# A change to a kernel

A Trainium2 kernel in Tile. Each change is traced through the code before it is run; then its result is given, and at the end why.

## The inputs

From the reference program:

~~~python
D_MODEL = 1024
BATCH = 1
SEQ = 256
DEPTH = 1
MEM_LEN = 256
NSA_HEADS = 8
NSA_GROUPS = 2
NSA_HPG = NSA_HEADS // NSA_GROUPS
NSA_DH = D_MODEL // 16
NSA_WIDTH = NSA_HEADS * NSA_DH
KV_WIDTH = NSA_GROUPS * NSA_DH
CMP_LEN = 32
CMP_STRIDE = 16
SEL_BLOCK = 64
SEL_TOP = 16
WINDOW = 512
NSA_QBLOCK = 64
CONV_WIDTH = D_MODEL // 2
CONV_K = 31
GLA_HEADS = 4
GLA_DK = D_MODEL // 16
GLA_DV = D_MODEL // 8
GLA_RANK = 16
GLA_TAU = 16.0
GLA_CHUNK = 64
REL_BUCKETS = 32
REL_MAX_DIST = 128
XA_HEADS = 4
XA_DH = D_MODEL // XA_HEADS
N_EXPERTS = 32
TOP_K = 4
D_EXPERT = D_MODEL
SWIGLU_ALPHA = 1.702
SWIGLU_LIMIT = 7.0
MOE_BLOCK = 128
N_BRANCH = 3
BRANCH_WIDTH = D_MODEL // 2
DEEPNORM_ALPHA = (2 * DEPTH) ** 0.25
DEEPNORM_BETA = (8 * DEPTH) ** -0.25
IN_SIZES = (NSA_WIDTH, 6 * KV_WIDTH, 3 * NSA_HEADS, 2 * CONV_WIDTH,
            GLA_HEADS * GLA_DK, GLA_HEADS * GLA_DK, GLA_HEADS * GLA_DV, GLA_RANK,
            GLA_HEADS * GLA_DV, N_BRANCH * D_MODEL)
~~~

The reference program's inputs, by name, type and shape:

~~~text
x: float32 [1, 256, 1024]
mem: float32 [1, 256, 1024]
rel_bias: float32 [32, 8]
w_in: float32 [1, 1024, 6952]
cmp_pe: float32 [1, 2, 32, 64]
cmp_w1: float32 [1, 2, 32, 64, 64]
cmp_b1: float32 [1, 2, 64]
cmp_w2: float32 [1, 2, 64, 64]
conv_w: float32 [1, 31, 512]
conv_b: float32 [1, 512]
conv_norm_g: float32 [1, 512]
conv_norm_b: float32 [1, 512]
gla_gate_w: float32 [1, 16, 256]
gla_gate_b: float32 [1, 256]
gla_norm_g: float32 [1, 128]
w_branch: float32 [1, 3, 512, 1024]
w_out: float32 [1, 1024, 1024]
xa_wq: float32 [1, 1024, 1024]
xa_wkv: float32 [1, 1024, 2048]
xa_wo: float32 [1, 1024, 1024]
router_w: float32 [1, 1024, 32]
router_b: float32 [1, 32]
expert_w_gu: float32 [1, 32, 1024, 2048]
expert_b_gu: float32 [1, 32, 2048]
expert_w_down: float32 [1, 32, 1024, 1024]
expert_b_down: float32 [1, 32, 1024]
norm_g: float32 [1, 3, 1024]
norm_b: float32 [1, 3, 1024]
~~~

## The kernel

This version passes the check below. Parts that the changes do not touch are left out, as marked.

~~~python
import math
from contextlib import ExitStack
import numpy as np
import concourse.bass as bass
import concourse.tile as tile
from concourse import mybir
import concourse._compat as _compat
def _warn_once_fixed(msg, *args, **kwargs):
    kwargs.pop("level", None)
_compat.warn_once_per_call_stack = _warn_once_fixed
_compat.log.warn_once_per_call_stack = _warn_once_fixed
try:
# ... lines 13 to 25 left out
P = 128
S = 256
D = 1024
E = 32
CAP = 64
# ... lines 31 to 44 left out
        self.tiles = tiles
# ... lines 46 to 49 left out
class Front:
    def __init__(self, tc, I):
        self.tc, self.nc, self.I = tc, tc.nc, I
        self.after, self.ahead, self.quick, self.pooled = [], [], 1, 0
# ... lines 54 to 72 left out
        at = 0
# ... lines 74 to 90 left out
        with self.tc.high_priority(offset=PRIO):
# ... lines 92 to 158 left out
    def consts(self, cst, keep):
        nc, I = self.nc, self.I
# ... lines 161 to 166 left out
        nc.gpsimd.affine_select(out=self.ident[:], in_=self.ones[:], pattern=[[-1, P]], compare_op=ALU.is_equal,
                                fill=0.0, base=0, channel_multiplier=1)
# ... lines 169 to 189 left out
    def rel_table(self, pool):
        nc, I = self.nc, self.I
# ... lines 192 to 197 left out
        nc.gpsimd.dma_start(oh, I['onehot'])
# ... lines 199 to 213 left out
        nc, I = self.nc, self.I
# ... lines 215 to 227 left out
    def conv_in(self, pool):
        nc, I = self.nc, self.I
# ... lines 230 to 234 left out
        for i in range(2):
            first = self.gate(sg[:, 2 * i:2 * i + 2, :], gb[i][:].rearrange("p (m t) -> p m t", m=2))
# ... lines 237 to 239 left out
        self.cu, self.first = u, first
    def conv_out(self, pool):
# ... lines 242 to 255 left out
        def end():
# ... lines 257 to 277 left out
            for m in range(4):
                nc.scalar.activation(y[:, m, :], y[:, m, :], AF.Identity, scale=cp[:, m, 32:33], bias=cp[:, m, 33:34])
# ... lines 280 to 288 left out
        nc, I = self.nc, self.I
# ... lines 290 to 309 left out
    def misc_in(self, keep, pool):
        nc, I = self.nc, self.I
# ... lines 312 to 318 left out
        with self.tc.issue_after(self.first.ins):
# ... lines 320 to 346 left out
        nc.scalar.activation(az[:], az[:], AF.Ln, bias=self.ones[:, 0:1])
# ... lines 348 to 353 left out
    def gla(self, pool, opool):
        nc, I = self.nc, self.I
        lm = pool.tile([P, 6, 64], I32, name="lm")
        nc.gpsimd.dma_start(lm[:], I['levels'])
        at = pool.tile([P, 2, 4, P], F32, name="gat")
# ... lines 359 to 365 left out
        for lev in range(-1, 8):
            if lev < 0:
                L = R = None
            else:
                hw = 1 << lev
                halves = lambda a: (lambda v: (v[:, :, 0, :], v[:, :, 1, :]))(
# ... lines 372 to 374 left out
                (bl, br), (dl, dr), (xl, xr) = halves(B), halves(dd[:]), halves(xx[:])
                ql, qr = halves(q)
                kl, kr = halves(k)
# ... lines 378 to 448 left out
        nc, I = self.nc, self.I
# ... lines 450 to 507 left out
    def nsa(self, pool, opool, wide):
# ... lines 509 to 512 left out
        def weights(t, br, g):
# ... lines 514 to 519 left out
            for i0 in range(0, 4, hb):
# ... lines 521 to 524 left out
                bias = wide[:, g * 4 + i0:g * 4 + i0 + hb, :]
                bias = bias[:, :, off:off + 225:16] if br == 0 else bias[:, :, off:off + nk]
                nc.vector.tensor_add(s[:, i0:i0 + hb, 0:nk],
                                     b[:].rearrange("p (i k) -> p i k", k=st)[:, 0:hb, 0:nk], bias)
# ... lines 529 to 533 left out
            for i in range(4):
                nc.scalar.activation(s[:, i, 0:nk], s[:, i, 0:nk], AF.Exp, bias=mx[:, i:i + 1], accum_out=cf[:, i:i + 1])
# ... lines 536 to 567 left out
        acc, before, pts = {}, [], []
# ... lines 569 to 584 left out
    def merge(self, pool, merged, br, o, first, last, mh, ml):
        nc, I = self.nc, self.I
        for half in range(2):
# ... lines 588 to 592 left out
            for i in range(2):
# ... lines 594 to 596 left out
                if first:
# ... lines 598 to 631 left out
    def mem_in(self, m):
        mem = self.ring.tile([P, 2, D], F32, name="w")
# ... lines 634 to 640 left out
    def queries(self, xo, q):
        for c in range(2):
            self.four(q[:, 4 * c:4 * c + 4, :], self.projT(self.I['xa_wq'], c * 512, xo), scale=1.0 / 16)
    def values(self, m, v, c):
        b = self.projN(self.I['xa_wkv'], D + c * 512, m)
        for t in range(2):
            self.copy(v[:, t, c * 512:c * 512 + 512], b[t][:])
    def weights(self, pool, q, kT, pr):
        nc = self.nc
        for t in range(2):
# ... lines 651 to 654 left out
            for h2 in range(2):
# ... lines 656 to 663 left out
                for hh in range(2):
                    h = h2 * 2 + hh
                    nc.scalar.activation(p[:, h, :], b[:, hh * S:hh * S + S], AF.Exp, bias=mx[:, h:h + 1],
# ... lines 667 to 684 left out
    def mixed(self, xo, v, pt):
        nc = self.nc
        oh, ol = xo
# ... lines 688 to 694 left out
class Moe:
    def __init__(self, f):
        self.f, self.nc, self.tc, self.I = f, f.nc, f.tc, f.I
    def prepare(self, cst, pool):
        nc, I, f = self.nc, self.I, self.f
# ... lines 700 to 719 left out
        nc.gpsimd.affine_select(out=tri[:], in_=ones[:], pattern=[[1, P]], compare_op=ALU.is_gt, fill=0.0, base=0,
# ... lines 721 to 726 left out
        nc.gpsimd.iota(self.io[:], pattern=[[1, P]], base=1, channel_multiplier=0, allow_small_or_imprecise_dtypes=True)
# ... lines 728 to 739 left out
    def route(self, cst, wk, w, o, into, enter, r, x2h, row):
# ... lines 741 to 761 left out
        def high(t, c):
            nc.scalar.activation(x2h[:, t, cols(c)], r[:, t, cols(c)], AF.Identity, scale=rs(t), bias=shift(t))
# ... lines 764 to 781 left out
        base = wk.tile([P, 2, E], F32, name="base")
        def moved(t):
            nc.vector.tensor_scalar_mul(base[:, t, :], self.rc[:, 0, :], shift(t))
            nc.vector.tensor_add(base[:, t, :], base[:, t, :], self.rc[:, 1, :])
        def largest(t):
            v = lg[:, t, 0:E]
            nc.vector.scalar_tensor_tensor(v, lb[t][:, 0:E], rs(t), base[:, t, :], op0=ALU.mult, op1=ALU.add)
# ... lines 789 to 797 left out
        def between(bank):
# ... lines 799 to 804 left out
        banks = f.out_proj(w, o, enter, {(0, 0): lambda b: rows(0, 0, b), (0, 1): first_rows, (1, 0): between}, into)
# ... lines 806 to 810 left out
        for c in range(2):
            high(1, c)
            nc.scalar.activation(r[:, 1, cols(c)], r[:, 1, cols(c)], AF.Identity, scale=rs(1), bias=shift(1))
# ... lines 814 to 823 left out
        for t in range(2):
            nc.scalar.activation(G[:, t, :], lg[:, t, 0:E], AF.Exp, bias=nm[:, t:t + 1])
# ... lines 826 to 845 left out
    def residual(self, gb, x2):
        nc, f = self.nc, self.f
        for i in range(2):
            dg = self.tile("xno", [P, D])
# ... lines 850 to 871 left out
    def load(self, e, last=False):
        W = {}
        for k in range(8):
            w = self.ring_of()
            self.nc.sync.dma_start(w[:].rearrange("p a b -> p (a b)"), self.I['expert_w_gu'][e, k * P:k * P + P, :])
            W[k] = w[:].rearrange("p a b -> p (a b)")
        for k in (0, 2, 1, 3):
# ... lines 879 to 881 left out
            for a, z in ((0, 1), (1, 2)) if last and k == 3 else ((0, 2),):
                self.nc.sync.dma_start(v[:, a * D:z * D].rearrange("p (j d) -> p j d", j=z - a), rows(a, z))
            for i in range(2):
                W[8 + 2 * k + i] = v[:, i * D:i * D + D]
        return W
    def biases(self, pool):
        nc, I = self.nc, self.I
        self.own = pool
        self.bt = self.tile("ye", [P, 2, 512])
# ... lines 891 to 893 left out
    def setup(self, cst):
        nc, f, t = self.nc, self.f, self.bt
        self.bd = self.tile("xno", [P, D])
# ... lines 897 to 905 left out
    def tile(self, name, shape, dt=F32, bufs=1):
        return (self.own if name == "ye" else self.wk).tile(shape, dt, name=name, bufs=bufs)
    def halves(self, name, n):
        v = self.tile(name, [P, 2, n], F32R)
        return [v[:, t, :] for t in range(2)]
    def onehot(self, pe, parts):
        for t in range(2):
            for e, base, n, c in parts:
                self.nc.vector.tensor_scalar(pe[t][:, c:c + n], self.io[:, 0:n], float(base), self.posm[:, t, e:e + 1],
                                             op0=ALU.add, op1=ALU.is_equal)
        return pe
    def take(self, pe, xn, c):
        b = self.pm.tile([P, 512], F32, name="m")
        n, s = pe[0].shape[1], slice(c * 512, c * 512 + 512)
        for i, (x, t) in enumerate(((self.x2h, 0), (self.x2l, 0), (self.x2h, 1), (self.x2l, 1))):
            self.nc.tensor.matmul(b[0:n, :], pe[t], x[:, t, s], start=(i == 0), stop=(i == 3))
        self.f.copy(xn[0:n, s], b[0:n, :])
    def turn(self, xn, xT, half):
        b = self.pm.tile([P, 512], F32, name="m")
        n = xT.shape[2]
        for i in range(4):
            d = half * 4 + i
            self.f.transpose(b[:, i * n:i * n + n], xn[0:n, d * P:d * P + P])
        for i in range(4):
            self.scaled(xT[:, half * 4 + i, :], b[:, i * n:i * n + n], half * 4 + i, half)
    def scaled(self, out, in_, d, on_dve):
# ... lines 932 to 934 left out
        else:
            self.nc.scalar.activation(out, in_, AF.Identity, scale=g, bias=t)
    def gather_T(self, pe, xT, xT1, j):
# ... lines 938 to 942 left out
        for v in range(2):
            d = 2 * j + v
            self.scaled(xT[:, d, :], b[:, v * S:v * S + P], d, v)
            self.scaled(xT1[:, d, :], b[:, v * S + P:v * S + S], d, v)
    def gather(self, pe, xn, xT):
        for c in range(2):
            self.take(pe, xn, c)
        for half in range(2):
            self.turn(xn, xT, half)
# ... lines 952 to 963 left out
    def gates_of(self, e, pe, w):
        return self.gates_T(self.gates(pe, [(e, 0, c, w) for c in range(0, P, w)], "xTo"), self.tile("pgTo", [P, 2, P]))
    def places(self, blocks):
        return [self.gu() if w == CAP else self.pm.tile([P, 512], F32, name="m") for _, w in blocks]
    def gu(self):
        return [self.pgu.tile([P, 512], F32, name=name) for name in "gu"]
    def up(self, e, W, blocks, gus, between=(), lag=0):
        nc = self.nc
        at = 4
# ... lines 973 to 975 left out
        if blocks[-1][1] != CAP:
# ... lines 977 to 979 left out
        def part(gu, xT, w, k):
            for c in range(4):
                h, j = c % 2, c // 2
                dst = gu[j][w * h:w * h + w, :] if w == CAP else gu[w * c:w * c + w, :]
                nc.tensor.matmul(dst, xT[:, k, :], W[k][:, c * 512:c * 512 + 512], start=(k == 0),
                                 stop=(k == 7 and at != 7), skip_group_check=True)
        def bias(gu, w):
            for j in range(2):
                if w == CAP:
                    nc.tensor.matmul(gu[j][:], pick, self.bg[:, j, :], start=False, stop=(at == 7), skip_group_check=True)
                else:
                    nc.tensor.matmul(gu[:], picks[:, P + 64 - 64 * j:2 * P + 64 - 64 * j], self.bg[:, j, :],
                                     start=False, stop=(at == 7 and j == 1), skip_group_check=True)
        for step in range(8 + lag):
            now = [(gu, xT, w, step - lag * i) for i, (gu, (xT, w)) in enumerate(zip(gus, blocks))]
            for gu, xT, w, k in now:
                if 0 <= k < 8:
                    part(gu, xT, w, k)
            for gu, xT, w, k in now:
                if k == at:
                    bias(gu, w)
            for when, fn in between:
# ... lines 1002 to 1004 left out
    def act(self, gu, w, uc):
        nc = self.nc
        n = 2 * w
        g, u = gu if w == CAP else (gu[0:64, :], gu[64:128, :])
        gc = self.tile("gc", [P, 512])
        sg = self.row(4)
        hs = [slice(0, 256), slice(256, 512)]
        def clip_g(s):
            nc.vector.tensor_scalar_min(gc[0:n, s], g[:, s], 7.0)
            nc.scalar.activation(sg[0:n, s], gc[0:n, s], AF.Sigmoid, scale=1.702)
        def clip_u(s):
            nc.vector.tensor_scalar(uc[0:n, s], u[:, s], 7.0, -7.0, op0=ALU.min, op1=ALU.max)
        def prod(s):
            nc.vector.tensor_mul(gc[0:n, s], gc[0:n, s], sg[0:n, s])
            nc.vector.scalar_tensor_tensor(uc[0:n, s], uc[0:n, s], 1.0, gc[0:n, s], op0=ALU.add, op1=ALU.mult)
        clip_g(hs[0])
        clip_u(hs[0])
        clip_g(hs[1])
        prod(hs[0])
        clip_u(hs[1])
        prod(hs[1])
        return uc
    def pick(self, e):
        pk = self.wk.tile([P, 64], F32, name="pk")
        self.nc.vector.tensor_scalar_mul(pk[:], self.half[:, 32:96], self.sel[:, e:e + 1])
        return pk
    def rows_up(self, W, xT, gu, pk, between=()):
        nc = self.nc
        for k in range(8):
            for c in range(4):
                nc.tensor.matmul(gu[32 * c:32 * c + 32, :], xT[:, k, :], W[k][:, c * 512:c * 512 + 512], start=(k == 0),
                                 stop=(k == 7), skip_group_check=True)
            if k == 4:
                for j in range(2):
                    nc.tensor.matmul(gu[64 * j:64 * j + 64, :], pk[:], self.bg[:, j, :].bitcast(F32), start=False, stop=False,
                                     skip_group_check=True)
            for when, fn in between:
                if when == k:
                    fn()
    def rows_down(self, W, uc, r, between=()):
        nc = self.nc
        hT = self.hT_of(uc, 32)
        pd = self.pm.tile([P, 512], F32, name="m")
        self.down(W, [(hT, 32, pd)], between)
        ye = self.ye[r:r + 32]
        for c in range(2):
            self.f.copy(ye[:, c, :], pd[64 * c + 32:64 * c + 64, :])
        for c in range(2):
            nc.vector.tensor_add(ye[:, c, :], ye[:, c, :], pd[64 * c:64 * c + 32, :])
    def hT_of(self, uc, w):
# ... lines 1055 to 1058 left out
        for i in range(2):
            for j in (2 * i, 2 * i + 1):
                f.transpose(b[:, j * n:j * n + n], uc[0:n, j * P:j * P + P])
            src = b[:, 2 * i * n:(2 * i + 2) * n].rearrange("p (j s) -> p j s", j=2)
            if i:
                nc.vector.tensor_copy(hT[:, 2 * i:2 * i + 2, 0:n], src)
            else:
                f.copy(hT[:, 2 * i:2 * i + 2, 0:n], src)
        return hT
    def down(self, W, blocks, between=()):
        ks = (0, 1, 4, 5, 2, 3, 6, 7)
        for i, k in enumerate(ks):
            h, j = k // 4, k % 4
            for hT, w, pd in blocks:
                for c in range(2):
                    p0 = 64 * c + (0 if w == CAP else 32 * (i % 2))
                    self.nc.tensor.matmul(pd[p0:p0 + w, :], hT[:, j, h * w:h * w + w], W[8 + k][:, c * 512:c * 512 + 512],
                                          start=(i < P // (2 * w)), stop=(i >= 8 - P // (2 * w)), skip_group_check=True)
            for at, fn in between:
                if at == i:
                    fn()
    def combine(self, pgT, ye, alone=False, last=False):
        for t in range(2):
            for c in range(2):
                rows, v = (slice(64 * c, 64 * c + 64), 0) if alone else (slice(0, P), c)
                self.nc.tensor.matmul(self.y[t][c][:], pgT[rows, t, :], ye[rows, v, :], start=False, stop=last,
                                      skip_group_check=True)
    def block_up(self, e, W, xT, w):
        blocks = [(xT, w)]
        gu = self.up(e, W, blocks, self.places(blocks))[0]
        return self.act(gu, w, self.tile("uc", [P, 512], bufs=2))
    def block_down(self, e, W, pe, uc, w, name="xno"):
        pgT = self.gates_of(e, pe, w)
        pd = self.pm.tile([P, 512], F32, name="m")
        self.down(W, [(self.hT_of(uc, w), w, pd)])
        ye = self.tile(name, [P, D])
        self.f.copy(ye[:, 0:512], pd[:])
        self.combine(pgT, ye[:].rearrange("p (c d) -> p c d", c=2), True)
    def run(self, out, split):
        nc, tc, f = self.nc, self.tc, self.f
        compute = [ENG.PE, ENG.Activation, ENG.DVE]
        order = [(i + FIRST) % E for i in range(E)]
        def slots_from(e):
            pe = self.halves("pe", P)
            parts = [(order[e + i], 0, CAP, i * CAP) for i in range(2)]
            gates = [(order[e + i], i * CAP, i * CAP, CAP) for i in range(2)]
            return self.onehot(pe, parts), gates
        def gates_all():
            b = self.pm.tile([P, 512], F32, name="m")
            for t in range(2):
                f.transpose(b[0:E, t * P:t * P + P], self.G[:, t, :])
            nc.vector.tensor_copy(GT, b[0:E, 0:S])
        def bias(t):
            for h in range(2):
                nc.tensor.matmul(self.y[t][h][:], GT[:, t * P:t * P + P], self.bd[0:E, h * 512:h * 512 + 512],
                                 start=False, stop=False, skip_group_check=True)
        def busy():
            b = self.pm.tile([P, 512], F32, name="m")
            for _ in range(8):
                nc.tensor.matmul(b[:], self.x2h[:, 0, 0:P], self.x2h[:, 0, 0:512], start=True, stop=True)
        GT = self.tile("pgTo", [P, 2, P])[0:E, 0:2, :].rearrange("e t p -> e (t p)")
        xT = self.wk.tile([P, 8, P], F32, name="xT0", tag="xn")
        xT1 = self.tile("xT", [P, 8, P])
        pe = [self.wk.tile([P, S], F32R, name="pe0", tag=tag, bufs=n)[:] for tag, n in (("pe", 1), ("pgT", 2))]
        zero = self.wk.tile([1, P], F32R, name="zero", tag="pg")
        nc.vector.tensor_scalar_mul(zero[:], self.io[0:1, :], 0.0)
        for t in range(2):
            nc.vector.tensor_tensor(out=pe[t].rearrange("p (e s) -> p e s", e=4), in0=self.io[:, None, 0:CAP].to_broadcast([P, 4, CAP]),
                                    in1=self.posm[:, t, FIRST:FIRST + 4, None].to_broadcast([P, 4, CAP]), op=ALU.is_equal)
        self.gate()
        self.cnt = self.mcst.tile([1, E + 1], I32, name="cnt")
        nc.vector.tensor_copy(self.cnt[:, 0:E], self.cf[:])
        nc.vector.tensor_reduce(self.cnt[:, E:E + 1], self.cf[:], axis=AX.X, op=ALU.max)
        xT2 = xT, xT1
        self.gather_T(pe, *xT2, 0)
        for t in range(2):
            for c in range(2):
                nc.tensor.matmul(self.y[t][c][:], zero[:], self.x2h[0:1, t, c * 512:c * 512 + 512], start=True, stop=False,
                                 skip_group_check=True)
        split()
        parts = [(order[e], e * CAP, e * CAP, CAP) for e in range(2)]
        pe0 = pe
        done, counts = None, {}
        def count(e):
# ... lines 1143 to 1150 stand in the diff
                gb, x2 = (self.ring_of(True)[:].rearrange("p a b -> p (a b)").rearrange("p (t d) -> p t d", t=2) for _ in range(2))
                self.residual(gb, x2)
            x = order[e]
            W = self.load(x, e == E - 1)
            first, end, lead = e == 0, e == E - 1, e % 2 == 0
            c = 0 if lead else CAP
            ahead = not lead and not end
            hooks, pk = [], self.pick(x)
            n = counts.pop(e)
            if lead:
                pg = self.gates(pe, parts)
                pgT = self.tile("pgT", [P, 2, P], bufs=2)
                hooks.append((5, lambda: self.gates_T(pg, pgT)))
            if ahead:
                pe1, parts1 = slots_from(e + 1)
                if e > 1:
                    xn1 = self.tile("xn", [P, D])
            if first:
                for j, at in ((1, 0), (2, 2), (3, 4)):
                    hooks.append((at, lambda j=j: self.gather_T(pe0, *xT2, j)))
                hooks.append((5, gates_all))
            if e in (MID + 2, MID + 4):
                self.add(x2, (e - MID) // 2 - 1)
                if e == MID + 2:
                    for i, name in enumerate(('norm_g', 'norm_b')):
                        nc.gpsimd.dma_start(x2[i:i + 1, 0, :], self.I[name][2:3, :])
            if e == MID + 6:
                self.last_rows(gb, x2[0:2, 0, :])
# ... lines 1179 to 1188 stand in the diff
                if ahead and e > 1:
                    for h in range(2):
                        self.take(pe1, xn1, h)
                if done:
                    self.combine(*done)
            def turns():
# ... lines 1195 to 1226 stand in the diff
                engines = compute + [ENG.SP]
                most = nc.values_load(self.cnt[0:1, E:E + 1], engines=engines, min_val=0, max_val=S)
            if not lead:
                done = pgT, self.ye[:]
            if ahead:
                pe, parts = pe1, parts1
                xT = xT1
        self.combine(*done, last=True)
        with tc.If(most > 96, label="rest"):
# ... lines 1236 to 1241 stand in the diff
        return xTo
    def remainder(self, e, engines):
        n = self.nc.values_load(self.cnt[0:1, e:e + 1], engines=engines, min_val=0, max_val=S)
        with self.tc.If(n > 96):
            W = self.load(e)
            for base in (96, 160, 224):
                w = min(CAP, S - base)
                pe = self.onehot([v[:, 0:w] for v in self.halves("pe", P)], [(e, base, w, 0)])
                xT = self.tile("xT", [P, 8, P])[:, :, 0:w]
                self.gather(pe, self.tile("xn", [P, D]), xT)
                self.block_down(e, W, pe, self.block_up(e, W, xT, w), w)
    def finish(self, gb, o, out):
        nc, f, y = self.nc, self.f, self.y
        mv = self.tile("mv", [P, 2, 4])
        mean, rs, shift = (lambda t, i=i: mv[:, t, i:i + 1] for i in (0, 2, 3))
        part = lambda t, a, z: y[t][a // 512][:, a % 512:a % 512 + z - a]
        def shifted(t):
            nc.vector.scalar_tensor_tensor(shift(t), mean(t), -1.0, rs(t), op0=ALU.mult, op1=ALU.mult)
        for t in range(2):
            st = self.tile("st", [P, 2, 6], bufs=2)
            for c in range(2):
                nc.vector.bn_stats(st[:, c, :], y[t][c][:])
                if t and not c:
                    shifted(0)
            nc.vector.bn_aggr(mv[:, t, 0:2], st[:])
            f.rpow(self.wk, rs(t), mv[:, t, 1:2], 1e-5, 1)
        for own, t, a, z in FIN:
            s, v = slice(a, z), o[:, t, a:z]
            if own:
                nc.vector.scalar_tensor_tensor(v, part(t, a, z), mean(t), gb[:, 0, s], op0=ALU.subtract, op1=ALU.mult)
                nc.vector.scalar_tensor_tensor(v, v, rs(t), gb[:, 1, s], op0=ALU.mult, op1=ALU.add)
            else:
                if t:
                    shifted(1)
                nc.scalar.activation(v, part(t, a, z), AF.Identity, scale=rs(t), bias=shift(t))
                for i, op in enumerate((ALU.mult, ALU.add)):
                    nc.gpsimd.tensor_tensor(out=v, in0=v, in1=gb[:, i, s], op=op)
        for t, a, z in FIO:
            nc.sync.dma_start(out[t * P:t * P + P, a:z], o[:, t, a:z])
def hybrid_layer(tc, I, out):
    nc = tc.nc
    f = Front(tc, I)
    with ExitStack() as top:
        cst = top.enter_context(tc.tile_pool(name="cst", bufs=1))
        f.ring = top.enter_context(tc.tile_pool(name="ring", bufs=R0, side="right"))
        f.dram = top.enter_context(tc.tile_pool(name="dram", bufs=1, space=DRAM))
        front = ExitStack()
        f.ps_s = front.enter_context(tc.tile_pool(name="ps_s", bufs=4, space=PSUM, side="right"))
        psb = ExitStack()
        f.ps_b = psb.enter_context(tc.tile_pool(name="ps_b", bufs=4, space=PSUM))
        f.wsp = front.enter_context(tc.tile_pool(name="wsp", bufs=2))
        mix = ExitStack()
        keep = mix.enter_context(tc.tile_pool(name="keep", bufs=1))
        f.consts(cst, keep)
        xn = f.ring.tile([P, 2, D], F32, name="w")
        xv = I['x'].rearrange("(t p) d -> p t d", p=P)
        for c in range(2):
            for t in range(2):
                nc.sync.dma_start(xn[:, t, c * 512:c * 512 + 512], xv[:, t, c * 512:c * 512 + 512])
            if c == 0:
                f.ahead = [f.fetch(I['w_in'], 0, GATE0, 512, parts=4)]
        with tc.high_priority(offset=2 * PRIO):
            f.x = f.to_T(xn, 8, keep, "x")
        f.after = [f.x[0][0:1, k, 0:4, None] for k in (7, 3)]
        outs = mix.enter_context(tc.tile_pool(name="outs", bufs=2))
        mgp = mix.enter_context(tc.tile_pool(name="mgp", bufs=2))
        conv, glas = ExitStack(), ExitStack()
        nsa1 = mix.enter_context(tc.tile_pool(name="nsa1", bufs=1))
        glap = glas.enter_context(tc.tile_pool(name="glap", bufs=1))
        convp = conv.enter_context(tc.tile_pool(name="convp", bufs=1, side="right"))
        f.conv_in(convp)
        rows3 = keep.tile([19, P], F32, name="rows3")
        nc.sync.dma_start(rows3[0:2, :], I['gla_gate_b'].rearrange("a (m p) -> (a m) p", p=P))
        nc.sync.dma_start(rows3[2:3, :], I['cmp_b1'].rearrange("k d -> (k d)")[None, :])
        for i, name in enumerate(('norm_g', 'norm_b')):
            nc.sync.dma_start(rows3[3 + 8 * i:11 + 8 * i, :], I[name][1, :].rearrange("(k p) -> k p", p=P))
        f.rowc = cst.tile([P, 19], F32, name="rowc")
        b = f.bank()
        with tc.issue_after(f.last.ins):
            f.transpose(b[:, 0:19], rows3[:])
# ... lines 1322 to 1337 left out
        with tc.high_priority(offset=2 * PRIO):
# ... lines 1339 to 1356 left out
        with tc.tile_pool(name="resp", bufs=1, reuse_waits="tile") as rp:
            gb = rp.tile([P, 2, D], F32, name="gb")
            f.bcast_rows(gb[:, 0, :], I['norm_g'][0:1, :])
            f.bcast_rows(gb[:, 1, :], I['norm_b'][0:1, :])
            res = rp.tile([P, 2, D], F32, name="res")
# ... lines 1362 to 1378 left out
        xo = eight(region("xoh", F32R)), eight(region("xol", F32R))
        xap = xa.enter_context(tc.tile_pool(name="xap", bufs=1, reuse_waits="tile"))
        f.four(kT[:, 0:4, :], k0)
        f.to_T(x1, 8, into=xo)
        f.four(kT[:, 4:8, :], f.keys(1, mem))
        f.queries(xo, q)
# ... lines 1385 to 1391 left out
        f.mixed(xo, v, pt)
        x2h = x2pool.tile([P, 2048], F32R, name="w")[:].rearrange("p (t d) -> p t d", t=2)
        manual = lambda: top.enter_context(tc.manual_schedule())
        with tc.tile_pool(name="rtp", bufs=1, reuse_waits="tile") as rtp:
            moe.route(cst, rtp, I['xa_wo'], xo, last, manual, x1, x2h, row)
# ... lines 1397 to 1406 left out
        moe.wk = wk = mo.enter_context(tc.tile_pool(name="wk", bufs=1, reuse_waits="tile"))
        moe.pgu = mo.enter_context(tc.tile_pool(name="pgu", bufs=1, space=PSUM, side="right", reuse_waits="tile"))
        moe.pm = mo.enter_context(tc.tile_pool(name="pm", bufs=2, space=PSUM, side="right", reuse_waits="tile"))
# ... lines 1410 to 1431 left out
def _constants():
# ... lines 1433 to 1439 left out
    onehot = (np.arange(33)[:, None] == bucket[None, :]).astype(np.float32)
# ... lines 1441 to 1446 left out
    return {'onehot': onehot, 'levels': levels}
# ... lines 1448 to 1458 left out
def kernel(**inputs):
# ... lines 1460 to 1467 left out
    out = nc.dram_tensor("out_0_dram", (1, S, D), F32, kind="ExternalOutput").ap()
# ... lines 1469 to 1472 left out
~~~

## The check

Each version is built for the chip and then run in the instruction-level simulator with its race detector on. The run must end, and the outputs must be finite and agree with the reference within bounds. A version can fail by a data race, a semaphore race, a deadlock, NaN or inf, wrong values, a read of memory that it has not written, or a refusal by the build. The simulator fills memory that was never written with NaN and refuses most reads of bytes that still belong to an earlier tile. Tile gives a tile its slot at its first write; tiles of one tag take their slots in the order in which the code first writes them, while other ready work may be reordered; a deadlock over slots is found when the kernel is built. The race detector takes semaphore waits and drains, with what follows from them, as order. Queue order serves between TensorE's matmuls and transposes, except in the row-tile case below; on another engine it does not order a compute instruction's write after an earlier compute instruction's read, whatever the distance. It also counts as data races, when nothing orders them, two engines on one PSUM bank and 32-partition quadrant, reads included; two matmuls from different row tiles of one tiling mode into one bank and quadrant; and two Pool instructions in which different Q7 cores both read or both write the same 16 partitions, the cores being counted from each operand's start partition. A wait on an engine's compute instruction covers its earlier compute instructions. Most reads of SBUF or PSUM bytes last written under another tensor's name are refused, padding included.

## Change 1, to the kernel above

~~~diff
--- before.py
+++ after.py
@@ -1143,8 +1143,6 @@
             counts[e] = nc.values_load(self.cnt[0:1, order[e]:order[e] + 1], engines=compute, min_val=0, max_val=S)
         def soon(label):
             tc.mark_branch_hint_location(label, "LikelyTaken", engines=[ENG.PE])
-        self.ye = self.tile("ye", [P, 2, 512])
-        nc.gpsimd.memset(self.ye[:], 0.0)
         count(0)
         for e in range(E):
             if e == MID:
@@ -1179,10 +1177,6 @@
             if not end:
                 count(e + 1)
             bank, other = self.gu()
-            self.rows_up(W, xT[:, :, c:c + 32], bank, pk, hooks)
-            if first:
-                for t in range(2):
-                    bias(t)
             following = "rest" if end else f"more{e + 1}"
             product = lambda gu: self.act(gu, 32, self.tile("uc", [P, 512], bufs=2))
             def middle():
@@ -1195,32 +1189,53 @@
                 if ahead and e > 1:
                     return [(4, lambda: self.turn(xn1, xT1, 0)), (6, lambda: self.turn(xn1, xT1, 1))]
                 return []
-            def few():
+            def upper(gu, i, between=()):
+                self.rows_up(W, xT[:, :, c + 32 * i:c + 32 * i + 32], gu, pk, between)
+            if first:
+                with tc.If(n > 32):
+                    self.early(x, W, 32)
+                    with tc.If(n > CAP):
+                        self.early(x, W, CAP)
+                upper(bank, 0, hooks)
+                for t in range(2):
+                    bias(t)
                 soon(following)
+                self.ye = self.tile("ye", [P, 2, 512])
+                nc.vector.memset(self.ye[:], 0.0)
                 uc = product(bank)
                 middle()
                 self.rows_down(W, uc, c, turns())
-            def more(third):
-                uc = product(bank)
-                if third:
+            else:
+                with tc.If(n > 32, label=f"more{e}") as some:
+                    soon(f"most{e}")
+                    upper(bank, 0, hooks)
                     peo = self.onehot(self.halves("peo", 32), [(x, CAP, 32, 0)])
-                self.rows_up(W, xT[:, :, c + 32:c + 64], other, pk)
-                uc2 = product(other)
-                middle()
-                if not third:
+                    uc = product(bank)
+                    upper(other, 1)
+                    uc2 = product(other)
+                    with tc.If(n > CAP, label=f"most{e}") as many:
+                        xo, xTo = self.tile("xno", [P, D]), self.tile("xTo", [P, 8, 32])
+                        for h in range(2):
+                            self.take(peo, xo, h)
+                        middle()
+                        for h in range(2):
+                            self.turn(xo, xTo, h)
+                        self.rows_up(W, xTo, bank, pk)
+                        self.rows_down(W, uc, c, turns())
+                        rest = self.act(bank, 32, self.tile("xno", [P, D])[:, 0:512])
+                        self.rows_down(W, uc2, c + 32)
+                        self.block_down(x, W, peo, rest, 32)
+                    with many.Else():
+                        soon(following)
+                        middle()
+                        self.rows_down(W, uc, c, turns())
+                        self.rows_down(W, uc2, c + 32)
+                with some.Else():
                     soon(following)
-                self.rows_down(W, uc, c, turns())
-                self.rows_down(W, uc2, c + 32)
-                if third:
-                    rest = self.block_up(x, W, self.over_take(peo), 32)
-                    self.block_down(x, W, peo, rest, 32)
-            with tc.If(n > 32, label=f"more{e}") as some:
-                with tc.If(n > CAP) as many:
-                    more(True)
-                with many.Else():
-                    more(False)
-            with some.Else():
-                few()
+                    upper(bank, 0, hooks)
+                    uc = product(bank)
+                    middle()
+                    self.rows_down(W, uc, c, turns())
             if done and lead:
                 done = None
             if end:
@@ -1236,6 +1251,10 @@
             for e in range(E):
                 self.remainder(e, engines)
         self.finish(gb, x2, out)
+    def early(self, e, W, base):
+        peo = self.onehot(self.halves("peo", 32), [(e, base, 32, 0)])
+        rest = self.block_up(e, W, self.over_take(peo, "ye"), 32)
+        self.block_down(e, W, peo, rest, 32, "ye")
     def over_take(self, peo, name="xno"):
         xo, xTo = self.tile(name, [P, D]), self.tile("xTo", [P, 8, 32])
         self.gather(peo, xo, xTo)
~~~

### Trace

1. The hunks, in order.
- Hunk 1 removes the `self.ye` tile (tag "ye", pool `self.own`, one slot, [P,2,512] fp32) and its Pool memset from before the loop.
- Hunk 2 removes the common `rows_up(..., bank, pk, hooks)` and the `bias(t)` matmuls from before the branch.
- Hunk 3 adds `upper`. Expert 0 now runs `early` under two Ifs, then a straight path in which `self.ye` is created and zeroed on DVE. The other experts get nested Ifs with `upper(bank, 0, hooks)` in each arm. The third block reuses `bank`. Tags touched include peo, xno, xTo, uc, g, u, m.
- Hunk 4 adds `early`, which takes `xo` and the result tile from tag "ye", [P,1024] fp32.

2. Size of tag "ye". `bt` is [P,2,512] × 4 B = 4096 B. The new [P,D] tiles are 1024 × 4 = 4096 B, so the slot does not grow. Its users in code order are `bt`, `xo` (base 32), ye (base 32), `xo` (base 64), ye (base 64), `self.ye`. Each `xo` is last read by `turn`, before `block_down` writes the next tile. Each result tile is last read by `combine(..., True)` inside the If. One slot is enough provided `bt` is finished in `setup`, whose lines are left out.

3. Zeroing `self.ye`. `nc.vector.memset(self.ye[:], 0.0)` is its first write and covers all 128 partitions. It comes before `rows_down(W, uc, c, ...)`, which writes rows 0:32. `combine` reads all 128 rows at e=2. Rows 32:64 stay zero for expert 0, so the gate columns for slots 32..63 add nothing and `early(x, W, 32)` is not counted twice. Expert 1 writes rows 64:96, and rows 96:128 when n > 32. For later pairs, stale finite rows meet gate columns of empty slots, which are zero. That holds for slots 32..63 whenever n ≤ 32.

4. What `early` reads at e=0. `peo` is written by `onehot` on both halves, all 32 columns. `take` reads `x2h` and `x2l`, with `split()` already issued. `places` with w=32 takes an "m" bank, so the live g and u tiles are untouched. `combine` uses `start=False` on `y`, after the `zero` matmuls with `start=True` set the bits over all four banks. The Trainium skill, page "PSUM — Partial Sum Buffer", states that such a matmul adds where the bit is set. `bias(t)` follows later, and the order of additions does not matter. In alone mode `ye[rows, 0, :]` reads columns 0:512, which `copy(ye[:, 0:512], pd[:])` fills on all partitions.

5. Tag "pgTo" at e=0. `run` creates `GT = self.tile("pgTo", [P, 2, P])` with bufs=1 before the loop. Its first write is in `gates_all`, hooked at k=5 of `upper(bank, 0, hooks)`. `early` reaches `gates_of`, which creates another "pgTo" tile. Does `GT` hold the slot that this tile needs?
- A slot is given at the first write. The write order is: early's tile (base 32), early's tile (base 64), then `GT`.
- Early's tiles are last read by `combine` inside the If, so the slot is free again before `gates_all`.
- `GT` is then read by `bias(t)`, and is done before any later `block_down`.

The suspicion closes on the position of the Ifs ahead of `upper`. The same argument covers `bank, other = self.gu()`, which are created before the If and written after it. At e=0 `other` is never written.

6. Tiles live across the early If.
- `pg = self.gates(pe, parts)` is made before the If and read by the k=5 hook after it. `gates_of` passes "xTo", while the lead call passes none. That points to a separate tag, but the body of `gates` is left out.
- Tag "xTo" inside `early`: `xTo` is read by `up`, then the gate tile is written in `block_down`. These uses are sequential.
- Tag "m", two slots: `take` ×2, `turn` ×2, the `places` bank, the bank of `gates_T`, `pd`, and the bank of `hT_of`. `pd` is first written in `down`, after the `hT_of` bank. At most two are live.

7. Hooks now traced twice. For lead e ≥ 2 the hook is `gates_T(pg, pgT)`, traced in both arms of `some`. `pgT` is created outside, first written inside either arm, and read outside by `combine` two experts later. With `bufs=2`, at e=2 the pair-0 tile is read in `middle()` while the new tile takes slot 1. At e=4 slot 0 is free, since its last read was at e=2. At e=30 the count is the same. Each arm writes the tile once. `bank` is likewise first written in both arms. How the builder assigns a slot for a first write in two arms is not shown. The earlier code had that shape for `other` and `xn1`, though that alone does not settle it.

8. The `many` arm, tag "xno" with one slot. `xo` is written by `take` and read by `turn`. `rest` is then written by `act`, and `block_down` creates ye under "xno". Does ye wait on `rest` while `rest` waits on ye? `rest` is last read by the transposes in `hT_of(uc, w)`. These come before `down` and before `copy(ye[:, 0:512], pd[:])`, so there is no cycle. `bd`, also "xno", is finished by `bias` at e=0, and `early` avoids that tag by using "ye". `residual`'s `dg` is used before the If of `MID`.

9. Tag "uc", two slots. `uc` and `uc2` are both live until their `rows_down`. The third product goes to "xno", so no third slot is requested. `act` writes `uc[0:64, 0:512]`, which is the range `hT_of` reads for n=64.

10. Reuse of `bank` for the third block. `rows_up(W, xTo, bank, pk)` overwrites the tile that `product(bank)` read on DVE. This is a write after read on one tile, and Tile places the wait. At k=0, four `start=True` matmuls each clear the bits of their own quadrant 32c. The bias matmul at k=4 adds on set bits. `pk` selects expert x as before. `xTo` is [P,8,32], fully written by two `turn` calls. `turn(xn1, xT1, ·)` at down steps 4 and 6 overwrites xT only after both `upper` calls have read columns c..c+64.

11. Neighbours. The DVE memset has no input and writes SBUF from partition 0. Removing the Pool memset removes no wait that another access relied on. `take(peo, ...)` writes `b[0:32]` and is copied by one engine. Labels: `soon(f"most{e}")` sits in the arm that contains the If of that label. `more1` still exists, and `more0` is no longer named anywhere.

12. Weighing. No printed line gives a slot cycle, an unwritten read or a double count. The riskiest new access is `early`'s write to the single "pgTo" slot while `GT` exists. It is closed by `gates_all` running only inside `upper(bank, 0, hooks)`, after the Ifs. The remaining doubt lies in unprinted lines (`gates`, `gates_T`, `setup`) and in how the builder handles tiles first written inside branches. The forecast is a pass.

Verdict before the run: it passes the check (chance of passing: 66 in 100).

### Result

The version passed the check. It also gave the right result on a Trainium2 chip.

## Why change 1 passed

A near version deadlocked:

~~~text
DeadlockException: Deadlock detected!
Tile uc_5235 (needed by I-5240, InstTensorScalarPtr from kernel.py::1016) is waiting for a slot of tag 'uc' (without tag= or offset=, a tile's tag is its name) of pool 'wk' (bufs=2); all of that tag's slots are held by uc_5079, uc_5126.
If the tiles on a line above must be live at the same time, raise bufs= for their tag or give some of them another tag.
  line 1488, in kernel: with _tile.TileContext(nc) as tc:
~~~

From that version to this one:

~~~diff
--- before.py
+++ after.py
@@ -1223,5 +1223,5 @@
                         self.rows_up(W, xTo, bank, pk)
                         self.rows_down(W, uc, c, turns())
-                        rest = product(bank)
+                        rest = self.act(bank, 32, self.tile("xno", [P, D])[:, 0:512])
                         self.rows_down(W, uc2, c + 32)
                         self.block_down(x, W, peo, rest, 32)
~~~

The tightest place is tag "uc" in the `many` arm. `product` allocates `self.tile("uc", [P, 512], bufs=2)`. `uc = product(bank)` and `uc2 = product(other)` fill both slots before the arm starts. The third block's product is issued after `rows_down(W, uc, c, turns())` and before `rows_down(W, uc2, c + 32)`.

The line that keeps it right is `rest = self.act(bank, 32, self.tile("xno", [P, D])[:, 0:512])`. It takes the single "xno" slot, whose holder `xo` is created in the same arm and last read by `turn`. `rest` is last read by the transposes of `hT_of`, before `block_down` copies into the next "xno" tile.

The near version has `rest = product(bank)`. The message says `uc_5235` waits for a slot of tag 'uc' (bufs=2) held by `uc_5079` and `uc_5126`, likely `uc` and `uc2`. The rule is the message's: tiles live together need as many slots. `uc2` is read only later. The last read of `uc` is issued earlier, yet its slot was still held, likely because `uc` is written outside the inner `tc.If` and read in both arms, so its release follows the whole block (not run). The earlier kernel also took three "uc" tiles, but all inside one arm, the third after both `rows_down` calls. The build stopped, so nothing reached a chip.

The trace in hindsight. The forecast was right. Step 9 decided it: "The third product goes to "xno", so no third slot is requested", with step 8 closing the "xno" cycle.

One sentence of step 9 falls short: "`uc` and `uc2` are both live until their `rows_down`". By that count the slot of `uc` would be free after `rows_down(W, uc, c, turns())` and the near version would have built, yet its message shows both "uc" slots still held at the third product. Step 7 leaves out that the second `pe0` tile also carries tag "pgT"; it is last read at e=0, so the count holds.

Steps 2 and 6 rested on left-out lines (`setup`, `gates`), and step 7 on builder behaviour for tiles first written in two arms. The pass settles these three doubts for this version.

To carry over. When a change moves tile writes out of a branch arm or adds a product inside a nested `tc.If`, count per tag the tiles live at each new first write against `bufs`. Count a tile written outside the If and read in its arms as likely holding its slot until the If ends.
